# Transformer block with two gated mixing branches and a gated feed-forward layer

A Trainium2 kernel in Tile, and a series of changes to it. Each change is traced through the code, then its result is given.

The kernel normalises the input in column pieces, projects it, runs a delta-rule branch and an attention branch over eight heads, gates and merges both, and ends with a gated feed-forward layer. Products with the weights are made on TensorE from high and low float32r halves, three matmuls per pair, and most of the large late ones run as seven-stage quadrant recursions in `wino_steps`. ScalarE and VectorE evacuate PSUM, and with GpSimd they split operands and combine quadrants, while `nc.sync` loads weights and spills intermediates to DRAM tensors. Tiles come from tagged pools such as `wp`, `slab`, `xp` and `lp`; a tile takes a slot of its tag at its first write and gives it back after its last reader. Data dependencies and the order of first writes within each tag order the engines, and generators such as `branch_plain` and `wino_steps` set the order in which the code writes the interleaved phases.

## The inputs

The reference program's inputs, by name, type and shape:

~~~text
x: float32 [1, 1024, 1024]
meta_tokens: float32 [16, 1024]
norm_mix_gain: float32 [1, 1024]
w_in: float32 [1, 1024, 11280]
conv_q: float32 [1, 4, 1024]
conv_k: float32 [1, 4, 1024]
conv_v: float32 [1, 4, 2048]
dn_a_log: float32 [1, 8]
dn_dt_bias: float32 [1, 8]
dn_out_norm_gain: float32 [1, 256]
sb_q_norm_gain: float32 [1, 128]
sb_k_norm_gain: float32 [1, 128]
w_branch_dn: float32 [1, 2048, 1024]
w_branch_sb: float32 [1, 1024, 1024]
w_out: float32 [1, 1024, 1024]
norm_ffn_gain: float32 [1, 1024]
w_ffn_in: float32 [1, 1024, 5632]
w_ffn_out: float32 [1, 2816, 1024]
~~~

## The kernel

This version passes the check below. Parts that the changes do not touch are left out, as marked.

~~~python
from contextlib import ExitStack
import numpy as np
import concourse.bass as bass
import concourse.tile as tile
from concourse import mybir
from concourse.masks import make_identity
F32 = mybir.dt.float32
R32 = mybir.dt.float32r
AF = mybir.ActivationFunctionType
ALU = mybir.AluOpType
AX = mybir.AxisListType
P = 128
D = 1024
KT = D // P
S = 1024
NM = 16
T = S + NM
NC = S // P
H = 8
DFF = 2816
NF = DFF // P
EPS = 1e-6
NK0 = 2
HSC = float(128 ** -0.5)
CONV_CHUNKS = ((0, 348), (344, 350), (690, 350))
FULL_CHUNKS = ((0, 348), (348, 346), (694, 346))
REAL_CHUNKS = ((NM, 512), (NM + 512, 512))
PIECES = ((0, 400), (400, 384), (784, 256))
def bc(ap, shape):
    return ap.broadcast_to(shape)
def build(tc, ctx, hT, w_mix, w_ab, w_bd, w_bs, w_o, w_fi, w_fo, small, adt, outT):
    nc = tc.nc
    PS = bass.MemoryType.PSUM
    DR = bass.MemoryType.DRAM
    cp = ctx.enter_context(tc.tile_pool(name="cp", bufs=1))
    wp = ctx.enter_context(tc.tile_pool(name="wp", bufs=2))
    slab = ctx.enter_context(tc.tile_pool(name="slab", bufs=16))
    dram = ctx.enter_context(tc.tile_pool(name="dram", bufs=1, space=DR))
    dramr = ctx.enter_context(tc.tile_pool(name="dramr", bufs=3, space=DR))
    ps_st = ExitStack()
    psp = ps_st.enter_context(tc.tile_pool(name="psp", bufs=3, space=PS))
    def pool(name, bufs, side=None):
        st = ExitStack()
        return st.enter_context(tc.tile_pool(name=name, bufs=bufs, side=side, reuse_waits="tile")), st
    def pj():
        return psp.tile([P, 512], F32, tag="pj", name="pj", bufs=3)
    def ptr():
        return psp.tile([P, 512], F32, tag="ptr", name="ptr", bufs=2)
    def pch():
        return psp.tile([P, 512], F32, tag="pch", name="pch", bufs=2)
    def pout():
        return psp.tile([P, 512], F32, tag="pout", name="pout", bufs=1)
    ident = cp.tile([P, P], F32, name="ident")
    make_identity(nc, ident)
    ones = cp.tile([P, P], F32, name="ones")
    nc.gpsimd.memset(ones, 1.0)
    nhalf = cp.tile([P, 32], F32, name="nhalf")
    nc.gpsimd.memset(nhalf, -0.5)
    def pow_nhalf(out, in_):
        n = in_.shape[-1]
        nc.gpsimd.tensor_tensor(out, in_, nhalf[: in_.shape[0], :n], op=ALU.pow)
    sm = cp.tile([P, 148], F32, name="sm")
# ... lines 63 to 68 left out
    gffn = sm[:, 140:148]
    ad = cp.tile([P, 16], F32, name="ad")
    nc.sync.dma_start(ad, adt.partition_broadcast(P))
    def load_w(src):
        wr = wp.tile([P, KT, P], F32, name="wr")
        nc.sync.dma_start(wr, src.rearrange("p (k c) -> p k c", c=P))
        wh = wp.tile([P, KT, P], R32, name="wh")
        wl = wp.tile([P, KT, P], R32, name="wl")
        nc.scalar.copy(wh, wr)
        nc.vector.tensor_tensor(wl, wr, wh.bitcast(F32), op=ALU.subtract)
        return wh, wl
    def mm3(ps, pairs):
        n = 3 * len(pairs)
        i = 0
        for (ah, al, bh, bl) in pairs:
            for (u, v) in ((ah, bh), (ah, bl), (al, bh)):
                nc.tensor.matmul(ps, u, v, start=(i == 0), stop=(i == n - 1))
                i += 1
    def projs(tiles, src, chunks):
        xh, xl = src
        for ci, (s, n) in enumerate(chunks):
            for (wh, wl), evac, m in tiles:
                ps = pj()
                mm3(ps[:m, :n], [(wh[:, k, :m], wl[:, k, :m], xh[k][:, s:s + n], xl[k][:, s:s + n])
                                 for k in range(KT)])
                evac(ci, ps[:m, :n], s, n)
    def proj(w, src, chunks, evac):
        projs([(w, evac, P)], src, chunks)
    rows_d = dram.tile([3, 9, H, P], F32, name="rows_d")
    odn_d = dram.tile([2 * H, P, S], F32, name="odn_d")
    osb_d = dram.tile([H, P, S], F32, name="osb_d")
    zs_d = dram.tile([2 * H, P, S], F32, name="zs_d")
    kt_d = dram.tile([H, P, T], F32, name="kt_d")
    kd_d = dram.tile([H, P, NC, P], F32, name="kd_d")
    tt_d = dram.tile([H, P, S], F32, name="tt_d")
    da_d = dram.tile([H, P, S], F32, name="da_d")
    h2_d = dram.tile([KT, P, S], F32, name="h2_d")
    act_d = dram.tile([NF, P, S], F32, name="act_d")
    gate_d = dram.tile([2 * KT, P, S], F32, name="gate_d")
    xh = [slab.tile([P, T], R32, tag="s", name=f"xh{k}") for k in range(KT)]
    xl = [slab.tile([P, T], R32, tag="s", name=f"xl{k}") for k in range(KT)]
# ... lines 110 to 112 left out
    p0 = p0ctx.enter_context(tc.tile_pool(name="p0", bufs=1))
    for pi, (s, n) in enumerate(PIECES):
        hx = p0.tile([P, KT, n], F32, name=f"hx{pi}")
# ... lines 116 to 118 left out
        if pi == 0:
            war = cp.tile([P, KT, 16], F32, name="war")
            nc.sync.dma_start(war, w_ab.rearrange("p (k c) -> p k c", c=16))
            wah = cp.tile([P, KT, 16], R32, name="wah")
            nc.scalar.copy(wah, war)
            wal = cp.tile([P, KT, 16], R32, name="wal")
            nc.vector.tensor_tensor(wal, war, wah.bitcast(F32), op=ALU.subtract)
            wk0 = [load_w(w_mix[8 + h]) for h in range(NK0)]
    def sums(pi):
        s, n = PIECES[pi]
        hx = hxs[pi]
        offs = [0] if pi == 0 else []
        o = NM if pi == 0 else 0
        while o < n:
            offs.append(o)
            o += P
        nj = len(offs)
        sq = p0.tile([P, KT, 400], F32, name="sq")
        for k in range(KT):
            if k % 2 == 0:
                nc.scalar.activation(sq[:, k, :n], hx[:, k], AF.Square)
            else:
                nc.vector.tensor_tensor(sq[:, k, :n], hx[:, k], hx[:, k], op=ALU.mult)
        for w in (4, 2, 1):
            nc.vector.tensor_tensor(sq[:, 0:w, :n], sq[:, 0:w, :n], sq[:, w:2 * w, :n], op=ALU.add)
        pss = ptr()
        for j, o in enumerate(offs):
            nc.tensor.matmul(pss[:, j:j + 1], sq[:, 0, o:o + P], ones[:, 0:1], start=True, stop=True)
        rr = p0.tile([P, 4], F32, name="rr", bufs=2)
        nc.vector.tensor_scalar(out=rr[:, :nj], in0=pss[:, :nj], scalar1=1.0 / D, scalar2=EPS,
                                op0=ALU.mult, op1=ALU.add)
        pow_nhalf(rr[:, :nj], rr[:, :nj])
        prow = ptr()
        for j, o in enumerate(offs):
            w = NM if pi == 0 and j == 0 else P
            nc.tensor.matmul(prow[:, o:o + w], bc(rr[:w, j:j + 1], (w, P)), ident[:w, :w], start=True, stop=True)
        return prow
    def norm(pi, prow):
        s, n = PIECES[pi]
        hx = hxs[pi]
        for k in range(KT):
            nc.vector.scalar_tensor_tensor(hx[:, k], hx[:, k], gmix[:, k:k + 1], prow[:, :n],
                                           op0=ALU.mult, op1=ALU.mult)
            nc.scalar.copy(xh[k][:, s:s + n], hx[:, k])
            (nc.gpsimd if k % 3 == 0 else nc.vector).tensor_tensor(
                xl[k][:, s:s + n], hx[:, k], xh[k][:, s:s + n].bitcast(F32), op=ALU.subtract)
# ... lines 165 to 172 left out
    bias = sml.tile([P, 9, H, 2], F32, name="bias")
    beta = sml.tile([P, 9, H], F32, name="beta")
    nbe = sml.tile([P, 9, H], F32, name="nbe")
    ekd = sml.tile([P, 9, H], F32, name="ekd")
    egl = sml.tile([P, 9, H], F32, name="egl")
    ttm = sml.tile([NM, H, NM], F32, name="ttm")
    dtm = sml.tile([NM, H, NM], F32, name="dtm")
# ... lines 180 to 182 left out
    def chain(*gens):
        for g in gens:
            yield from g
    def merge(*gens):
        gens = list(gens)
        while gens:
            for g in list(gens):
                if next(g, merge) is merge:
                    gens.remove(g)
    blk = dnc.tile([P, 8], F32, name="blk")
# ... lines 193 to 196 left out
    id16 = dnc.tile([P, 16], F32, name="id16")
    nc.vector.tensor_reduce(out=id16, in_=ident.rearrange("p (b i) -> p i b", i=16), axis=AX.X, op=ALU.add)
    blk2 = dnc.tile([P, 2], F32, name="blk2")
    nc.vector.tensor_reduce(out=blk2, in_=blk.rearrange("p (k two) -> p two k", two=2), axis=AX.X, op=ALU.add)
    m16 = dnc.tile([P, 32], F32, name="m16")
# ... lines 202 to 204 left out
    def gates(n):
        for _ in range(n):
            j = next(gi)
            spill_tile(72 + j, gate_d[j], False)
            yield
    def spill_tile(m, dst, silu):
        w = load_w(w_mix[m])
        def ev(ci, ps, s, n):
            gt = gp.tile([P, 512], F32, name="gt")
            nc.scalar.activation(gt, ps, AF.Sigmoid)
            if silu:
                nc.vector.tensor_tensor(gt, gt, ps, op=ALU.mult)
            nc.sync.dma_start(dst[:, ci * 512:(ci + 1) * 512], gt)
        proj(w, xn, REAL_CHUNKS, ev)
    def conv_evac(y, m):
        def ev(ci, ps, s, n):
            o = s if ci == 0 else s + 4
            e = s + n
            nc.scalar.activation(y[:, o:e], ps[:, o - s:n], AF.Copy, scale=cw[:, m, 3:4])
            for j in (2, 1, 0):
                sh = 3 - j
                oo = max(o, sh)
                nc.vector.scalar_tensor_tensor(y[:, oo:e], ps[:, oo - s - sh:n - sh], cw[:, m, j:j + 1],
                                               y[:, oo:e], op0=ALU.mult, op1=ALU.add)
            sg = gp.tile([P, 512], F32, tag="gt", name="sg")
            nc.scalar.activation(sg[:, :e - o], y[:, o:e], AF.Sigmoid)
            nc.vector.tensor_tensor(y[:, o:e], y[:, o:e], sg[:, :e - o], op=ALU.mult)
        return ev
    def conv_tile(y, m):
        proj(load_w(w_mix[m]), xn, CONV_CHUNKS, conv_evac(y, m))
    def tokview(t):
        return t.rearrange("p (n t) -> p n t", t=P)
    full = p1.tile([P, P], F32, name="full")
    nc.gpsimd.affine_select(out=full, in_=ones, pattern=[[1, P]], compare_op=ALU.is_ge,
                            fill=0.0, base=0, channel_multiplier=-1)
    suf = p1.tile([P, P], F32, name="suf")
    nc.gpsimd.affine_select(out=suf, in_=ones, pattern=[[-1, P]], compare_op=ALU.is_gt,
                            fill=0.0, base=0, channel_multiplier=1)
    loc = p1.tile([P, P], F32, name="loc")
    nc.gpsimd.tensor_copy(loc, full)
    nc.gpsimd.memset(loc[0:64, 64:128], 0.0)
    b2m = p1.tile([P, P], F32, name="b2m")
# ... lines 247 to 250 left out
    abT = p1.tile([16, T], F32, name="abT")
    def ev_ab(ci, ps, s, n):
        nc.scalar.copy(abT[:, s:s + n], ps)
    yk0 = [ap_.tile([P, T], F32, name="yk", bufs=4) for h in range(NK0)]
# ... lines 255 to 260 left out
    ab = p1.tile([P, 9, 16], F32, name="ab")
# ... lines 262 to 265 left out
    a = p1.tile([P, 9, H], F32, name="a")
    nc.vector.tensor_tensor(a, ab[:, :, 0:8], bc(ad[:, 8:16].unsqueeze(1), sh), op=ALU.add)
    nab = p1.tile([P, 9, H], F32, name="nab")
    nc.vector.scalar_tensor_tensor(nab, a, -1.0, a, op0=ALU.mult, op1=ALU.min)
    e = p1.tile([P, 9, H], F32, name="e")
    nc.scalar.activation(e, nab, AF.Exp)
    u = p1.tile([P, 9, H], F32, name="u")
# ... lines 273 to 275 left out
    u2 = p1.tile([P, 9, H], F32, name="u2")
    nc.vector.tensor_tensor(u2, u, u, op=ALU.mult)
    lnu = p1.tile([P, 9, H], F32, name="lnu")
# ... lines 279 to 284 left out
    na = p1.tile([P, 8], F32, name="na")
    nc.scalar.activation(na, ad[:, 0:8], AF.Exp)
    nc.vector.tensor_scalar(out=na, in0=na, scalar1=-1.0, scalar2=None, op0=ALU.mult)
    g = p1.tile([P, 9, H], F32, name="g")
# ... lines 289 to 296 left out
    def pgv(j):
        return pg[:, j * 72:(j + 1) * 72].rearrange("p (n h) -> p n h", h=H)
    gl = p1.tile([P, 72], F32, name="gl")
# ... lines 300 to 302 left out
    eg = p1.tile([P, 9, H], F32, name="eg")
# ... lines 304 to 310 left out
    rws = p1.tile([72, 3, P], F32, name="rws")
    nc.scalar.copy(rws, prw[:72, 0:384].rearrange("p (a b) -> p a b", b=P))
    nc.sync.dma_start(rows_d.rearrange("a n h t -> (n h) a t"), rws)
    growm = p1.tile([NM, H, NM], F32, name="growm")
    nc.sync.dma_start(growm, rows_d[0, 8, :, 0:NM].partition_broadcast(NM))
    browm = p1.tile([NM, H, NM], F32, name="browm")
# ... lines 317 to 325 left out
    def keys_a(h):
        if h < NK0:
            yk = yk0[h]
        else:
            yk = ap_.tile([P, T], F32, name="yk", bufs=4)
            conv_tile(yk, 8 + h)
        kT = ap_.tile([P, NC, P], F32, name="kT")
        so = ap_.tile([P, 9], F32, name="so")
        nc.gpsimd.memset(so[:, 8:9], 0.0)
        sq = ap_.tile([P, P], F32, name="sqx", bufs=1)
# ... lines 336 to 346 left out
        rk = ap_.tile([P, 9], F32, name="rk")
# ... lines 348 to 350 left out
    def keys_a2(h):
# ... lines 352 to 354 left out
        rkr = ap_.tile([9, P], F32, name="rkr")
        nc.scalar.copy(rkr, prk[:9, :P])
        rkd = dramr.tile([T], F32, name="rkd")
        nc.sync.dma_start(rkd[0:NM].unsqueeze(0), rkr[8:9, 0:NM])
        nc.sync.dma_start(rkd[NM:T].rearrange("(n t) -> n t", t=P), rkr[0:8, :])
        rkrow = ap_.tile([P, T], F32, name="rowx")
# ... lines 361 to 364 left out
        se = ap_.tile([P, NC], F32, name="se")
# ... lines 366 to 368 left out
    def keys_b(h):
        yk = kst[h]
        gr = ap_.tile([P, NC, P], F32, name="gr")
        nc.sync.dma_start(gr, rows_d[0, 0:NC, h, :].partition_broadcast(P))
        lt = ap_.tile([P, NC, P], F32, name="lt")
# ... lines 374 to 390 left out
        cmpd = ap_.tile([P, 9, 16], F32, name="cmpd")
        nc.gpsimd.memset(cmpd[:, 8, :], 0.0)
        nc.vector.tensor_tensor(cmpd[:16, 8, :], pm[:16, 0:16], dtm[:, h, :], op=ALU.mult)
        tmp = ap_.tile([P, NC, 8, 16], F32, name="tmp", bufs=1)
# ... lines 395 to 398 left out
        ld = dramr.tile([8, 16 * 144], F32, name="ld")
        nc.sync.dma_start(ld.rearrange("b (j f) -> (b j) f", j=16), cmpd.rearrange("p n i -> p (n i)"))
        lrep = ap_.tile([P, 16, 9, 16], F32, name="lrep")
# ... lines 402 to 405 left out
    def keys_c(h):
        lt, lrep = kst[h]
        X = ap_.tile([P, 9, 16], F32, name="X")
        nc.vector.tensor_copy(X, bc(id16.unsqueeze(1), (P, 9, 16)))
        for j in range(15):
            w = 15 - j
            pr = ap_.tile([P, 9, 16], F32, name="pr", bufs=1)
# ... lines 413 to 416 left out
        t32 = ap_.tile([P, NC, 32], F32, name="t32")
# ... lines 418 to 421 left out
    tmf = ap_.tile([P, NC, P], F32, name="tmf", bufs=1)
    ttu = ap_.tile([P, NC, 64], F32, name="ttu", bufs=1)
    for t_ in (tmf, ttu):
        nc.gpsimd.memset(t_, 0.0)
    BL = [slice(32 * b, 32 * b + 32) for b in range(4)]
    lo, up = slice(0, 64), slice(64, P)
    def keys_c2(h):
        lt, t32 = kst.pop(h)
        tm, tu = tmf, ttu
        def ps32(t, n):
            return t[:, 32 * n:32 * n + 32]
        def vw(t, w=32):
            return t.rearrange("p (n t) -> p n t", t=w)
# ... lines 435 to 438 left out
        m32 = ap_.tile([P, NC, 32], F32, name="m32")
# ... lines 440 to 444 left out
        xm = ap_.tile([P, NC, 32], F32, name="xm")
# ... lines 446 to 459 left out
        x32 = ap_.tile([P, NC, 32], F32, name="x32")
# ... lines 461 to 476 left out
        x64 = ap_.tile([P, NC, 64], F32, name="x64")
# ... lines 478 to 484 left out
    def dn_conv(h, js):
        for j in js:
            if (h, j) not in ycv:
                ycv[h, j] = cv.tile([P, T], F32, name=f"y{j}")
                conv_tile(ycv[h, j], h if j == 0 else 16 + 2 * h + j - 1)
    zi = iter(range(2 * H))
    def zgate(n):
        for _ in range(n):
            j = next(zi)
            spill_tile(32 + j, zs_d[j], True)
# ... lines 495 to 514 left out
    def dn_prep(h):
        kt = dp.tile([P, T], F32, name="kt")
        nc.sync.dma_start(kt, kt_d[h])
        tm = dq.tile([P, NC, P], F32, name="tm")
        nc.sync.dma_start(tm.rearrange("p n t -> p (n t)"), tt_d[h])
        da = dq.tile([P, NC, P], F32, name="da")
        nc.sync.dma_start(da.rearrange("p n t -> p (n t)"), da_d[h])
        er = dq.tile([P, NC, P], F32, name="er")
# ... lines 523 to 528 left out
        sqq = dq.tile([P, S], F32, name="sqx")
# ... lines 530 to 533 left out
        cq = dp.tile([P, 8], F32, name="cq")
# ... lines 535 to 537 left out
        cq2 = dp.tile([P, 8], F32, name="cq2")
        nc.gpsimd.tensor_tensor(cq2, cq, cq, op=ALU.mult)
        qd = dp.tile([P, NC, P], F32, name="qd")
        nc.gpsimd.tensor_tensor(qd, tokview(yq[:, NM:]), er, op=ALU.mult)
        ka = dq.tile([P, NC, 2, P], F32, name="ka")
        mt = dp.tile([P, NC, 2, P], F32, name="mt")
# ... lines 544 to 565 left out
        kdm = dp.tile([NM, P], F32, name="kdm", bufs=1)
        nc.vector.tensor_scalar(out=kdm, in0=pm[:16, 0:128], scalar1=ekd[:16, 8, h:h + 1], scalar2=None,
                                op0=ALU.mult)
        vbm = dp.tile([NM, 256], F32, name="vbm", bufs=1)
# ... lines 570 to 576 left out
        Sst = dp.tile([P, 256], F32, name="S", bufs=3)
        nc.vector.tensor_copy(Sst, ps0[:, 0:256])
        vb = dp.tile([P, NC, 256], F32, name="vb")
# ... lines 580 to 589 left out
    def dn_scan(h):
        ks, Sst, vb, qd, mt, cq, cq2 = dst_.pop(h)
        for hf in range(2):
            osb = dp.tile([P, 4, 256], F32, name="osb")
            so = dp.tile([P, 4], F32, name="so")
            for j in range(4):
# ... lines 596 to 598 left out
                rt = dp.tile([P, 256], F32, name="rt")
                nc.vector.scalar_tensor_tensor(rt, pks[:, 0:256], nbe[:, n, h:h + 1], vb[:, n, :],
                                               op0=ALU.mult, op1=ALU.add)
                if n < NC - 1:
                    pds = pch()
                    nc.tensor.matmul(pds[:, 0:256], mt[:, n, 0, :], rt, start=True, stop=True)
                    S2 = dp.tile([P, 256], F32, name="S", bufs=3)
# ... lines 606 to 615 left out
            f = dp.tile([P, 4], F32, name="f")
# ... lines 617 to 624 left out
            for v in range(2):
                zt = dp.tile([P, 512], F32, name="zt")
# ... lines 627 to 637 left out
    sr, sr_st = pool("sr", 1, "right")
    def split_pool(dst_h, dst_l, src):
        nc.scalar.copy(dst_h, src)
        nc.vector.tensor_tensor(dst_l, src, dst_h.bitcast(F32), op=ALU.subtract)
    sst = {}
    def sb_prep(h):
        sx = sl_[0] if h % 2 else sr
        qh = sx.tile([P, S], R32, name="qh")
        ql = sx.tile([P, S], R32, name="ql")
        kh = sx.tile([P, T], R32, name="kh")
        kl = sx.tile([P, T], R32, name="kl")
        w = load_w(w_mix[56 + h])
        ky = sr.tile([P, T], F32, name="ky")
        sqk = sr.tile([P, T], F32, name="sqk")
        def ev_k(ci, ps, s, n):
            nc.scalar.copy(ky[:, s:s + n], ps)
            nc.scalar.activation(sqk[:, s:s + n], ps, AF.Square)
# ... lines 655 to 660 left out
        rk = sr.tile([P, 9], F32, name="rk")
# ... lines 662 to 665 left out
        sqq = sr.tile([P, T], F32, name="sqk")
        def ev_q(ci, ps, s, n):
            c = slice(ci * 512, (ci + 1) * 512)
            nc.scalar.activation(sqq[:, c], ps, AF.Square)
            nc.scalar.activation(qh[:, c], ps, AF.Copy, scale=sbqg)
            nc.vector.scalar_tensor_tensor(ql[:, c], ps, sbqg, qh[:, c].bitcast(F32),
                                           op0=ALU.mult, op1=ALU.subtract)
# ... lines 673 to 675 left out
        rkr = sr.tile([9, P], F32, name="rkr")
        nc.scalar.copy(rkr, prk[:9, :P])
        rkd = dramr.tile([T], F32, name="rkd")
        nc.sync.dma_start(rkd[0:NM].unsqueeze(0), rkr[8:9, 0:NM])
        nc.sync.dma_start(rkd[NM:T].rearrange("(n t) -> n t", t=P), rkr[0:8, :])
        rkrow = sr.tile([P, T], F32, name="rkrow")
# ... lines 682 to 687 left out
        cq = sx.tile([P, 8], F32, name="cq")
# ... lines 689 to 691 left out
        ncq = sx.tile([P, 8], F32, name="ncq")
# ... lines 693 to 696 left out
        vy = sl_[0].tile([P, T], F32, name="vy")
        def ev_v(ci, ps, s, n):
            nc.scalar.copy(vy[:, s:s + n], ps)
# ... lines 700 to 702 left out
    def sb_att(h):
        sl = sl_[0]
        qh, ql, kh, kl, vy, cq, ncq = sst.pop(h)
        vh = sl.tile([P, 9, P], R32, name="vh")
        vl = sl.tile([P, 9, P], R32, name="vl")
# ... lines 708 to 718 left out
        for pr in range(NC // 2 - 1, -1, -1):
            nb = 2 * pr + 2
            wth = sl.tile([P, 9, 2, P], R32, name="wth")
            wtl = sl.tile([P, 9, 2, P], R32, name="wtl")
            for half in range(2):
                i = 2 * pr + half
                K = NM + P * (i + 1)
                nch = -(-K // 512)
                step = (-(-K // nch) + 1) // 2 * 2
                spt = sl.tile([P, T], F32, name="spt", bufs=3)
                kpt = sl.tile([P, T + 2], F32, name="kpt", bufs=2)
# ... lines 730 to 770 left out
            ot = sl.tile([P, 256], F32, name="ot", bufs=2)
# ... lines 772 to 785 left out
    Q = ("11", "12", "21", "22")
    HS = (slice(0, 512), slice(512, 1024))
    def quad(q):
        return 4 * (q[0] == "2"), HS[q[1] == "2"]
    def sub(out, a, b, eng=None):
        (eng or nc.vector).tensor_tensor(out, a, b, op=ALU.subtract)
    def add(out, a, b, eng=None):
        (eng or nc.vector).tensor_tensor(out, a, b, op=ALU.add)
    def mul(out, a, b, eng=None):
        (eng or nc.vector).tensor_tensor(out, a, b, op=ALU.mult)
    def v4(t):
        return t.rearrange("p (a b) -> p a b", a=2)
    def ent(ts, k):
        return ts[k // 2][:, k % 2]
    def sblock(pool_, name):
        w_ = T if pool_ is slab else S
        return [[v4(pool_.tile([P, w_], R32, tag="s", name=f"{name}{i}{j}")[:, :1024]) for j in range(2)]
                for i in range(2)]
    def split2(b, i, src, eng=None):
        n = src.shape[1]
        hi, lo_ = b[i]
        nc.scalar.copy(hi[:, :n], src)
        sub(lo_[:, :n], src, hi[:, :n].bitcast(F32), eng)
    def split_of(ts, kh, name, pool_=None, eng=None):
        b = sblock(pool_ or slab, name)
        for i, t in enumerate(ts):
            split2(b, i, t[:, :min(2, kh - 2 * i)], eng)
        return b
    wsn = [0]
    def w_split(src):
        n = src.shape[1]
        wsn[0] += 1
        t = wp.tile([P, KT, P], R32, tag=("wh", "wl")[wsn[0] % 2], name="ws")
        hi, lo_ = t[:, 0:n], t[:, 4:4 + n]
        nc.scalar.copy(hi, src)
        sub(lo_, src, hi.bitcast(F32))
        return hi, lo_
    def mmw(ps, w, b, kh):
        n = 3 * kh
        i = 0
        for k in range(kh):
            bh, bl = (t[:, k % 2] for t in b[k // 2])
            for (x, y) in ((w[0][:, k], bh), (w[0][:, k], bl), (w[1][:, k], bh)):
                nc.tensor.matmul(ps, x, y, start=(i == 0), stop=(i == n - 1))
                i += 1
    mgp, mg_st = pool("mgp", 1, "right")
    tpr, tpr_st = pool("tpr", 2, "right")
    mg = {q: [v4(mgp.tile([P, S], F32, name=f"mg{q}{i}")) for i in range(2)] for q in Q}
    late = {}
    def branch_plain():
        bs = []
        for k in range(4):
            r = tpr.tile([P, S], F32, name="stg")
            nc.sync.dma_start(r, odn_d[k])
            hi = slab.tile([P, T], R32, tag="s", name="sh")[:, :S]
            nc.scalar.copy(hi, r)
            lo_ = slab.tile([P, T], R32, tag="s", name="sl")[:, :S]
            sub(lo_, r, hi.bitcast(F32))
            bs.append((hi, lo_))
        yield
        for m in range(KT):
            if "lp" in late:
                r = late["lp"].tile([P, S], F32, tag=f"u{m % 2}", name="wr").rearrange("p (k c) -> p k c", c=P)
            else:
                r = wp.tile([P, KT, P], F32, tag="wr", name="wr")
            nc.sync.dma_start(r[:, 0:4], w_bd[m, :, 0:512].rearrange("p (k c) -> p k c", c=P))
            w = w_split(r[:, 0:4])
            for h in range(2):
                ps = pj()
                mm3(ps, [(w[0][:, k], w[1][:, k], bs[k][0][:, HS[h]], bs[k][1][:, HS[h]]) for k in range(4)])
                nc.scalar.copy(ent(mg[("1" if m < 4 else "2") + str(h + 1)], m % 4), ps)
            yield
    pfn = [0]
    bn = [0]
    def bank(t):
        if "psf" not in late:
            bn[0] += t == "pb"
            return pj() if t == "pa" else (ptr, pch)[bn[0] % 2]()
        psf = late["psf"]
        return psf.tile([P, 512], F32, tag=t, name=t)
    def pf():
        pfn[0] += 1
        return bank(("pa", "pb")[pfn[0] % 2])
    def xt(i):
        return v4(late["xp"].tile([P, S], F32, tag=f"x{i}", name="x"))
    def wt(i):
        return late["lp"].tile([P, 2, 4, P], F32, tag=f"w{i}", name="w").rearrange("p a k c -> p a (k c)")
    BQ, AQ = ("11", "21", "12", "22"), ("11", "12", "21", "22")
    def g_load(bsrc, b0, asrc, a0, kh, bt, at, steps=range(4)):
        for bq, aq in [(BQ[i], AQ[i]) for i in steps]:
            if bsrc is not None:
                r, hs = b0 + kh * (bq[0] == "2"), HS[bq[1] == "2"]
                for i, t in enumerate(bt[bq]):
                    n = min(2, kh - 2 * i)
                    nc.sync.dma_start(t[:, :n], bsrc[r + 2 * i:r + 2 * i + n, :, hs].rearrange("k p s -> p k s"))
            m, k = 4 * (aq[0] == "2"), (a0 + kh * (aq[1] == "2")) * P
            for i, t in enumerate(at[aq]):
                nc.sync.dma_start(t[:, :, 0:kh * P],
                                  asrc[m + 2 * i:m + 2 * i + 2, :, k:k + kh * P].rearrange("m p x -> p m x"))
        return kh, bt, at
    def wino_steps(kh, B, A, evac, s2=None):
        gx = nc.gpsimd
        def stage(name, ws, b, tag):
            for p in range(4):
                w = w_split(ent(ws, p)[:, 0:kh * P].rearrange("p (k c) -> p k c", c=P))
                ps = bank(tag)
                mmw(ps, w, b, kh)
                evac(name, p, ps)
        def bop(f, o, a, b, eng=None):
            for i in range(2):
                n = min(2, kh - 2 * i)
                f(B[o][i][:, :n], B[a][i][:, :n], B[b][i][:, :n], eng)
        def aop(f, o, a, b, eng=None):
            for x, y, z in zip(o, a, b):
                f(x[:, :, 0:kh * P], y[:, :, 0:kh * P], z[:, :, 0:kh * P], eng)
        b11 = split_of(B["11"], kh, "b")
        stage("1", A["11"], b11, "pa")
        yield
        b21 = split_of(B["21"], kh, "b")
        stage("2", A["12"], b21, "pb")
        yield
        bop(sub, "11", "12", "11")
        bop(sub, "11", "22", "11")
        t2 = split_of(B["11"], kh, "b")
        s2 = s2 or [wp.tile([P, KT, P], F32, tag="wr", name="s2").rearrange("p (a k) c -> p a (k c)", a=2)
              for i in range(2)]
        aop(sub, A["11"], A["11"], A["21"], gx)
        aop(sub, s2, A["22"], A["11"], gx)
        stage("6", s2, t2, "pa")
        bop(sub, "21", "11", "21", gx)
        bop(sub, "12", "22", "12", gx)
        bop(sub, "11", "22", "11")
        aop(add, A["21"], A["21"], A["22"], gx)
        aop(sub, A["12"], A["12"], s2, gx)
        t3 = split_of(B["12"], kh, "b")
        stage("7", A["11"], t3, "pb")
        t4 = split_of(B["21"], kh, "b")
        stage("4", A["22"], t4, "pa")
        t1 = split_of(B["11"], kh, "b")
        b22 = split_of(B["22"], kh, "b")
        stage("5", A["21"], t1, "pb")
        stage("3", A["12"], b22, "pa")
    def wino(*args):
        merge(wino_steps(*args))
    def u_tiles():
        return [v4(late["lp"].tile([P, S], F32, tag=f"u{i}", name="u")) for i in range(2)]
    def accumulate(C, u, final):
        def evac(name, p, ps):
            up = ent(u, p)
            c = {q: ent(C[q], p) for q in Q}
            gx = nc.gpsimd
            if name == "1":
                nc.scalar.copy(up, ps)
                add(c["11"], c["11"], up, gx)
            elif name == "2":
                add(c["11"], c["11"], ps)
                final("11", p)
            elif name == "6":
                add(up, up, ps)
                add(c["12"], c["12"], up, gx)
            elif name == "7":
                add(up, up, ps)
                add(c["21"], c["21"], up, gx)
                add(c["22"], c["22"], up, gx)
            elif name == "4":
                sub(c["21"], c["21"], ps)
                final("21", p)
            elif name == "5":
                add(c["22"], c["22"], ps)
                add(c["12"], c["12"], ps)
                final("22", p)
            else:
                add(c["12"], c["12"], ps)
                final("12", p)
        return evac
    def gate(j, q, p):
        r, hs = quad(q)
        g_ = late["g"].tile([P, 512], F32, tag="g", name="g", bufs=late["n"])
        nc.sync.dma_start(g_, gate_d[j * KT + r + p, :, hs])
        return g_
    def gate_dn(q, p):
        c = ent(mg[q], p)
        mul(c, c, gate(0, q, p), nc.gpsimd if q == "21" else None)
    def sb_evac(u):
        v = []
        def gated(q, p, t, eng=None):
            mul(t, t, gate(1, q, p), eng)
            c = ent(mg[q], p)
            add(c, c, t, nc.gpsimd)
        def tmp():
            return late["g"].tile([P, 512], F32, tag="g", name="t", bufs=late["n"])
        def evac(name, p, ps):
            up = ent(u, p)
            gx = nc.gpsimd
            if name == "1":
                nc.scalar.copy(up, ps)
            elif name == "2":
                t = tmp()
                add(t, up, ps)
                gated("11", p, t)
            elif name == "6":
                add(up, up, ps)
            elif name == "7":
                if p % 2 == 0:
                    v.append(v4(wp.tile([P, KT, P], F32, tag="wr", name="v").rearrange("p k c -> p (k c)")))
                add(ent(v, p), up, ps)
            elif name == "4":
                t = tmp()
                sub(t, ent(v, p), ps)
                gated("21", p, t, gx)
            elif name == "5":
                add(ent(v, p), ent(v, p), ps)
                add(up, up, ps)
                gated("22", p, ent(v, p), gx)
            else:
                add(up, up, ps)
                gated("12", p, up)
        return evac
    def slots(bs, ws):
        return ({q: [xt(i) for i in s_] for q, s_ in zip(("11", "21", "12", "22"), bs)},
                {q: [wt(i) for i in s_] for q, s_ in zip(("11", "12", "21", "22"), ws)})
    B1, B2, B3, B4 = (0, 1), (2, 3), (4, 5), (6, 7)
    plain = branch_plain()
    next(plain)
    bt = {"11": [v4(slab.tile([P, T], F32, tag="s", name="b11r")[:, :S]) for i in range(2)]}
    at = {"11": [v4(tpr.tile([P, S], F32, name="stg")) for i in range(2)]}
    s2 = []
    merge(sb_att(H - 1))
    merge(next(plain) for _ in range(7))
    g_load(odn_d, 4, w_bd, 4, 3, bt, at, (0,))
    uw = [wp.tile([P, KT, P], F32, tag="wr", name="u").rearrange("p (a k) c -> p a (k c)", a=2) for i in range(2)]
    dn_a = wino_steps(3, bt, at, accumulate(mg, uw, lambda q, p: None), s2)
    next(dn_a)
    for st in (sl_st, gp_st):
        st.close()
    xp, xp_st = pool("xp", 1)
    lp, lp_st = pool("lp", 1)
    late.update(xp=xp, lp=lp)
    for bq, aq, i in (("21", "12", B2), ("12", "21", B3), ("22", "22", B4)):
        bt[bq] = [xt(k) for k in i]
        at[aq] = [wt(k) for k in i]
    s2 += [wt(k) for k in B1]
    g_load(odn_d, 4, w_bd, 4, 3, bt, at, (1, 2, 3))
    next(dn_a)
    merge(plain)
    merge(dn_a)
    ps_st.close()
    late["psf"] = ctx.enter_context(tc.tile_pool(name="psf", bufs=4, space=PS, reuse_waits="tile"))
    tpr_st.close()
    lg, lg_st = pool("lg", 1)
    late.update(g=lg, n=5)
    bt, wt_ = slots((B1, B2, B3, B4), (B1, B4, B3, B2))
    wino(*g_load(odn_d, 10, w_bd, 10, 3, bt, wt_), accumulate(mg, u_tiles(), gate_dn))
    bt, wt_ = slots((B1, B2, B3, B4), (B1, B2, B3, B4))
    wino(*g_load(osb_d, 0, w_bs, 0, 4, bt, wt_), sb_evac(u_tiles()))
    lg_st.close()
    lh, lh_st = pool("lh", 1)
    ssq = [lh.tile([P, 512], F32, name=f"ssq{i}") for i in range(2)]
    started = [False, False]
    h2 = {}
    h2t, wt_ = slots((B3, B2, B1, B4), (B1, B4, B3, B2))
    for q in ("11", "22", "21", "12"):
        r, hs = quad(q)
# ... lines 1049 to 1051 left out
    def h2_final(q, p):
        r, hs = quad(q)
        i = int(q[1]) - 1
        c = ent(h2[q], p)
        nc.sync.dma_start(h2_d[r + p, :, hs], c)
        if not started[i]:
            started[i] = True
            nc.scalar.activation(ssq[i], c, AF.Square)
        else:
            sq = lh.tile([P, 512], F32, name="sq2", bufs=1)
            nc.scalar.activation(sq, c, AF.Square)
            add(ssq[i], ssq[i], sq, nc.vector if p == 3 and q != "11" else nc.gpsimd)
    def norm2_sum(i):
        pss = pf()
        for j in range(4):
            nc.tensor.matmul(pss[:, j:j + 1], ssq[i][:, j * P:(j + 1) * P], ones[:, 0:1], start=True, stop=True)
        r2 = lh.tile([P, 4], F32, name="r2", bufs=2)
        nc.vector.tensor_scalar(out=r2, in0=pss[:, 0:4], scalar1=1.0 / D, scalar2=EPS, op0=ALU.mult, op1=ALU.add)
        pow_nhalf(r2, r2)
        return r2
    def norm2_row(r2):
        prow = pf()
        for j in range(4):
            nc.tensor.matmul(prow[:, j * P:(j + 1) * P], bc(r2[:, j:j + 1], (P, P)), ident, start=True, stop=True)
        return prow
    def norm2_scale(q, prow):
        for k in range(4):
            c = ent(h2[q], k)
            nc.vector.scalar_tensor_tensor(c, c, gffn[:, 4 * (q[0] == "2") + k:4 * (q[0] == "2") + k + 1], prow,
                                           op0=ALU.mult, op1=ALU.mult)
    first_half = {}
    def h2_next(q, p):
        h2_final(q, p)
        if q == "22":
            nc.scalar.activation(ent(h2[q], p), ent(h2[q], p), AF.Copy, scale=gffn[:, 4 + p:5 + p])
        if q == "22" and p == 2:
            first_half["r"] = norm2_sum(0)
        if q == "12" and p == 0:
            row = norm2_row(first_half["r"])
            for q_, n in (("11", "b11"), ("21", "b21")):
                norm2_scale(q_, row)
                first_half[n] = split_of(h2[q_], 4, n)
    wino(*g_load(None, 0, w_o, 0, 4, mg, wt_), accumulate(h2, u_tiles(), h2_next))
    b11, b21 = first_half["b11"], first_half["b21"]
    def product(w, b):
        ps = pf()
        mmw(ps, w, b, 4)
        return ps
    def load_raw(src, t):
        nc.sync.dma_start(t, src)
        return t.rearrange("p (k c) -> p k c", c=P)
    fst = {}
    LEAD = 4
    def raw_tile(j):
        if j < 0:
            return wp.tile([P, KT, P], F32, tag="wr", name="wr").rearrange("p k c -> p (k c)")
        return xp.tile([P, S], F32, tag=f"x{j}", name="x")
    def raw_pair(f):
        a, b = (2, 3) if f % 2 else (-1, -1)
        return load_raw(w_fi[f], raw_tile(a)), load_raw(w_fi[NF + f], raw_tile(b))
    def ffn_a(f):
        raw = (load_raw(w_fi[f], raw_tile(-1)),) if f < LEAD else raw_pair(f)
        w1, w2 = w_split(raw[0][:, 0:4]), w_split(raw[0][:, 4:8])
        ac = fw.tile([P, S], F32, name="ac", bufs=5)
        p1 = product(w1, b11)
        nc.scalar.copy(ac[:, HS[1]], p1)
        p2 = product(w2, b21)
        add(ac[:, HS[0]], ac[:, HS[1]], p2)
        fst[f] = (raw if f >= LEAD else None, ac)
    def ffn_b(f):
        raw, ac = fst.pop(f)
        rg, ru = raw or raw_pair(f)
        h0, h1 = HS
        def comb(op, a, b):
            r = fw.tile([P, 4, P], F32, tag="sc", name="sc", bufs=3)
            nc.gpsimd.tensor_tensor(r, a, b, op=op)
            return r
        def gate(hs, v):
            nc.scalar.activation(v, ac[:, hs], AF.Sigmoid)
            mul(ac[:, hs], ac[:, hs], v)
        a11, a12, a21, a22 = rg[:, 0:4], rg[:, 4:8], ru[:, 0:4], ru[:, 4:8]
        s1 = comb(ALU.add, a21, a22)
        w5 = w_split(s1)
        s2 = comb(ALU.subtract, s1, a11)
        w6 = w_split(s2)
        s4 = comb(ALU.subtract, a12, s2)
        w3 = w_split(s4)
        yield
        u, v, v2 = uv[0][:, f % 2], uv[1][:, 0], uv[1][:, 1]
        gate(h0, v)
        p5 = product(w5, t1)
        p3 = product(w3, b22)
        p6 = product(w6, t2)
        add(u, ac[:, h1], p6)
        add(ac[:, h1], u, p5)
        add(ac[:, h1], ac[:, h1], p3)
        gate(h1, v2)
        p4 = product(w_split(a22), t4)
        s3 = comb(ALU.subtract, a11, a21)
        p7 = product(w_split(s3), t3)
        add(u, u, p7)
        add(v, u, p5)
        mul(ac[:, h1], ac[:, h1], v)
        sub(u, u, p4)
        mul(ac[:, h0], ac[:, h0], u)
        nc.sync.dma_start(act_d[f], ac)
    mg_st.close()
    fw, fw_st = pool("fw", 1, "right")
    t1, t2 = sblock(slab, "t1"), sblock(slab, "t2")
    ffn_a(0)
    r2 = norm2_sum(1)
    ffn_a(1)
    row = norm2_row(r2)
    rows = lh.tile([P, 512], F32, name="rows")
    nc.scalar.copy(rows, row)
    norm2_scale("12", row)
    for k in range(4):
        mul(ent(h2["22"], k), ent(h2["22"], k), rows, nc.gpsimd)
    for f in range(2, LEAD):
        ffn_a(f)
    for st in (lh_st, lp_st):
        st.close()
    sl3, sl3_st = pool("sl3", 12)
    b22, t3, t4 = sblock(sl3, "b22"), sblock(sl3, "t3"), sblock(sl3, "t4")
    fb = ffn_b(0)
    next(fb)
    def each(f, o, a, b, dst, eng=None):
        for i in range(2):
            if f:
                f(h2[o][i], h2[a][i], h2[b][i], eng)
            split2(dst, i, h2[o][i], eng)
    each(sub, "11", "12", "11", t1)
    each(None, "22", None, None, b22, nc.gpsimd)
    each(sub, "11", "22", "11", t2)
    each(sub, "12", "22", "12", t3, nc.gpsimd)
    each(sub, "21", "11", "21", t4)
    uv = [xt(4), xt(5)]
    X1, X2, X3, X4, X5, X6, X7, X8 = ((6, 7), (8, 9), (2, 3), (10, 11), (0, 1), (12, 13), (4, 5), (14, 15))
    plan = ((0, 4, (X1, X2, X3, X4), (X5, X6, X7, X8)), (8, 4, (X3, X2, X1, X4), (X5, X8, X7, X6)),
            (16, 3, (X1, X2, X3, X4), (X5, X6, X7, X8)))
    def ft(n):
        return v4(late["fo"].tile([P, S], F32, tag=n, name=n))
    def fslots(gi, steps):
        f0, kh, bs, ws = plan[gi]
        tiles = [[xt(i) if i < 8 else ft(f"b{i}") for i in s_] for k in steps for s_ in (bs[k], ws[k])]
        bt = {BQ[k]: tiles[2 * j] for j, k in enumerate(steps)}
        at = {AQ[k]: tiles[2 * j + 1] for j, k in enumerate(steps)}
        g_load(act_d, f0, w_fo, f0, kh, bt, at, steps)
        return bt, at
# ... lines 1201 to 1213 left out
    def out_final(q, p):
        r, hs = quad(q)
        nc.sync.dma_start(outT[:, r + p, hs], ent(h3[q], p))
# ... lines 1217 to 1232 left out
    def mt(w):
        k, m = w.shape
        return np.ascontiguousarray(
            w.reshape(k // P, P, m // P, P).transpose(2, 1, 0, 3)).reshape(m // P, P, (k // P) * P)
# ... lines 1237 to 1243 left out
    def col(v):
        return v.reshape(-1, P).T
# ... lines 1246 to 1254 left out
TCOPT = dict(schedule_with_timeline_sim=True)
_ORDER = ("hT", "w_mix", "w_ab", "w_bd", "w_bs", "w_o", "w_fi", "w_fo", "small", "adt")
def _program(arrays):
    import concourse.bacc as bacc
    nc = bacc.Bacc("TRN2", target_bir_lowering=False, num_devices=1)
    args = [nc.dram_tensor(f"in_{n}_dram", arrays[n].shape, F32, kind="ExternalInput").ap() for n in _ORDER]
    out = nc.dram_tensor("out_0_dram", (P, KT, S), F32, kind="ExternalOutput").ap()
    with tile.TileContext(nc, **TCOPT) as tc, ExitStack() as ctx:
        build(tc, ctx, *args, out)
    return nc
def kernel(**inputs):
    from concourse.bass_utils import run_bass_kernel_spmd
    arrays = {k: np.ascontiguousarray(v) for k, v in _layout(inputs).items()}
    nc = _program(arrays)
    r = run_bass_kernel_spmd(nc, [{f"in_{k}_dram": v for k, v in arrays.items()}], core_ids=[0])
    o = np.asarray(r.results[0]["out_0_dram"])
    return np.ascontiguousarray(o.transpose(2, 1, 0)).reshape(1, S, D)
~~~

## The check

Each version is built for the chip and then run in the instruction-level simulator with its race detector on. The run must end, and the outputs must be finite and agree with the reference within bounds. A version can fail by a data race (a PSUM bank conflict among them), a semaphore race, a deadlock, NaN or inf, wrong values, a read of memory that it has not written, or a refusal by the build. The simulator fills memory that was never written with NaN and refuses most reads of bytes that still belong to an earlier tile. Tile gives a tile its slot at its first write; tiles of one tag take their slots in the order in which the code first writes them, while other ready work may be reordered; a deadlock over slots is found when the kernel is built.

## Change 1, to the kernel above

This one passes the check and is taken as given; a later change starts from it.

~~~diff
--- before.py
+++ after.py
@@ -1101,7 +1101,7 @@
         nc.sync.dma_start(t, src)
         return t.rearrange("p (k c) -> p k c", c=P)
     fst = {}
-    LEAD = 4
+    LEAD = 3
     def raw_tile(j):
         if j < 0:
             return wp.tile([P, KT, P], F32, tag="wr", name="wr").rearrange("p k c -> p (k c)")
@@ -1112,7 +1112,7 @@
     def ffn_a(f):
         raw = (load_raw(w_fi[f], raw_tile(-1)),) if f < LEAD else raw_pair(f)
         w1, w2 = w_split(raw[0][:, 0:4]), w_split(raw[0][:, 4:8])
-        ac = fw.tile([P, S], F32, name="ac", bufs=5)
+        ac = fw.tile([P, S], F32, name="ac", bufs=4)
         p1 = product(w1, b11)
         nc.scalar.copy(ac[:, HS[1]], p1)
         p2 = product(w2, b21)
@@ -1122,6 +1122,12 @@
         raw, ac = fst.pop(f)
         rg, ru = raw or raw_pair(f)
         h0, h1 = HS
+        def w_split3(src):
+            hi = fw.tile([P, 4, P], R32, tag="ws", name="wsh", bufs=6)
+            lo_ = fw.tile([P, 4, P], R32, tag="ws", name="wsl", bufs=6)
+            nc.scalar.copy(hi, src)
+            sub(lo_, src, hi.bitcast(F32))
+            return hi, lo_
         def comb(op, a, b):
             r = fw.tile([P, 4, P], F32, tag="sc", name="sc", bufs=3)
             nc.gpsimd.tensor_tensor(r, a, b, op=op)
~~~

## Change 2, on top of change 1

~~~diff
--- before.py
+++ after.py
@@ -831,7 +831,6 @@
     mgp, mg_st = pool("mgp", 1, "right")
     tpr, tpr_st = pool("tpr", 2, "right")
     mg = {q: [v4(mgp.tile([P, S], F32, name=f"mg{q}{i}")) for i in range(2)] for q in Q}
-    late = {}
     def branch_plain():
         bs = []
         for k in range(4):
@@ -844,10 +843,7 @@
             bs.append((hi, lo_))
         yield
         for m in range(KT):
-            if "lp" in late:
-                r = late["lp"].tile([P, S], F32, tag=f"u{m % 2}", name="wr").rearrange("p (k c) -> p k c", c=P)
-            else:
-                r = wp.tile([P, KT, P], F32, tag="wr", name="wr")
+            r = wp.tile([P, KT, P], F32, tag="wr", name="wr")
             nc.sync.dma_start(r[:, 0:4], w_bd[m, :, 0:512].rearrange("p (k c) -> p k c", c=P))
             w = w_split(r[:, 0:4])
             for h in range(2):
@@ -855,21 +851,26 @@
                 mm3(ps, [(w[0][:, k], w[1][:, k], bs[k][0][:, HS[h]], bs[k][1][:, HS[h]]) for k in range(4)])
                 nc.scalar.copy(ent(mg[("1" if m < 4 else "2") + str(h + 1)], m % 4), ps)
             yield
+    plain = branch_plain()
+    next(plain)
+    merge(sb_att(H - 1))
+    merge(plain)
+    for st in (sl_st, gp_st):
+        st.close()
+    ps_st.close()
+    psf = ctx.enter_context(tc.tile_pool(name="psf", bufs=4, space=PS, reuse_waits="tile"))
+    xp, xp_st = pool("xp", 1)
+    lp, lp_st = pool("lp", 1)
     pfn = [0]
-    bn = [0]
     def bank(t):
-        if "psf" not in late:
-            bn[0] += t == "pb"
-            return pj() if t == "pa" else (ptr, pch)[bn[0] % 2]()
-        psf = late["psf"]
         return psf.tile([P, 512], F32, tag=t, name=t)
     def pf():
         pfn[0] += 1
         return bank(("pa", "pb")[pfn[0] % 2])
     def xt(i):
-        return v4(late["xp"].tile([P, S], F32, tag=f"x{i}", name="x"))
+        return v4(xp.tile([P, S], F32, tag=f"x{i}", name="x"))
     def wt(i):
-        return late["lp"].tile([P, 2, 4, P], F32, tag=f"w{i}", name="w").rearrange("p a k c -> p a (k c)")
+        return lp.tile([P, 2, 4, P], F32, tag=f"w{i}", name="w").rearrange("p a k c -> p a (k c)")
     BQ, AQ = ("11", "21", "12", "22"), ("11", "12", "21", "22")
     def g_load(bsrc, b0, asrc, a0, kh, bt, at, steps=range(4)):
         for bq, aq in [(BQ[i], AQ[i]) for i in steps]:
@@ -883,7 +884,7 @@
                 nc.sync.dma_start(t[:, :, 0:kh * P],
                                   asrc[m + 2 * i:m + 2 * i + 2, :, k:k + kh * P].rearrange("m p x -> p m x"))
         return kh, bt, at
-    def wino_steps(kh, B, A, evac, s2=None):
+    def wino(kh, B, A, evac):
         gx = nc.gpsimd
         def stage(name, ws, b, tag):
             for p in range(4):
@@ -900,14 +901,12 @@
                 f(x[:, :, 0:kh * P], y[:, :, 0:kh * P], z[:, :, 0:kh * P], eng)
         b11 = split_of(B["11"], kh, "b")
         stage("1", A["11"], b11, "pa")
-        yield
         b21 = split_of(B["21"], kh, "b")
         stage("2", A["12"], b21, "pb")
-        yield
         bop(sub, "11", "12", "11")
         bop(sub, "11", "22", "11")
         t2 = split_of(B["11"], kh, "b")
-        s2 = s2 or [wp.tile([P, KT, P], F32, tag="wr", name="s2").rearrange("p (a k) c -> p a (k c)", a=2)
+        s2 = [wp.tile([P, KT, P], F32, tag="wr", name="s2").rearrange("p (a k) c -> p a (k c)", a=2)
               for i in range(2)]
         aop(sub, A["11"], A["11"], A["21"], gx)
         aop(sub, s2, A["22"], A["11"], gx)
@@ -925,10 +924,8 @@
         b22 = split_of(B["22"], kh, "b")
         stage("5", A["21"], t1, "pb")
         stage("3", A["12"], b22, "pa")
-    def wino(*args):
-        merge(wino_steps(*args))
     def u_tiles():
-        return [v4(late["lp"].tile([P, S], F32, tag=f"u{i}", name="u")) for i in range(2)]
+        return [v4(lp.tile([P, S], F32, tag=f"u{i}", name="u")) for i in range(2)]
     def accumulate(C, u, final):
         def evac(name, p, ps):
             up = ent(u, p)
@@ -965,7 +962,8 @@
         return g_
     def gate_dn(q, p):
         c = ent(mg[q], p)
-        mul(c, c, gate(0, q, p), nc.gpsimd if q == "21" else None)
+        mul(c, c, gate(0, q, p))
+    late = {}
     def sb_evac(u):
         v = []
         def gated(q, p, t, eng=None):
@@ -1005,36 +1003,13 @@
         return ({q: [xt(i) for i in s_] for q, s_ in zip(("11", "21", "12", "22"), bs)},
                 {q: [wt(i) for i in s_] for q, s_ in zip(("11", "12", "21", "22"), ws)})
     B1, B2, B3, B4 = (0, 1), (2, 3), (4, 5), (6, 7)
-    plain = branch_plain()
-    next(plain)
-    bt = {"11": [v4(slab.tile([P, T], F32, tag="s", name="b11r")[:, :S]) for i in range(2)]}
-    at = {"11": [v4(tpr.tile([P, S], F32, name="stg")) for i in range(2)]}
-    s2 = []
-    merge(sb_att(H - 1))
-    merge(next(plain) for _ in range(7))
-    g_load(odn_d, 4, w_bd, 4, 3, bt, at, (0,))
-    uw = [wp.tile([P, KT, P], F32, tag="wr", name="u").rearrange("p (a k) c -> p a (k c)", a=2) for i in range(2)]
-    dn_a = wino_steps(3, bt, at, accumulate(mg, uw, lambda q, p: None), s2)
-    next(dn_a)
-    for st in (sl_st, gp_st):
-        st.close()
-    xp, xp_st = pool("xp", 1)
-    lp, lp_st = pool("lp", 1)
-    late.update(xp=xp, lp=lp)
-    for bq, aq, i in (("21", "12", B2), ("12", "21", B3), ("22", "22", B4)):
-        bt[bq] = [xt(k) for k in i]
-        at[aq] = [wt(k) for k in i]
-    s2 += [wt(k) for k in B1]
-    g_load(odn_d, 4, w_bd, 4, 3, bt, at, (1, 2, 3))
-    next(dn_a)
-    merge(plain)
-    merge(dn_a)
-    ps_st.close()
-    late["psf"] = ctx.enter_context(tc.tile_pool(name="psf", bufs=4, space=PS, reuse_waits="tile"))
+    bt, wt_ = slots((B1, B2, B3, B4), (B1, B2, B3, B4))
+    wt_["11"] = [v4(tpr.tile([P, S], F32, name="stg")) for i in range(2)]
+    wino(*g_load(odn_d, 4, w_bd, 4, 3, bt, wt_), accumulate(mg, u_tiles(), lambda q, p: None))
     tpr_st.close()
     lg, lg_st = pool("lg", 1)
     late.update(g=lg, n=5)
-    bt, wt_ = slots((B1, B2, B3, B4), (B1, B4, B3, B2))
+    bt, wt_ = slots((B3, B2, B1, B4), (B1, B4, B3, B2))
     wino(*g_load(odn_d, 10, w_bd, 10, 3, bt, wt_), accumulate(mg, u_tiles(), gate_dn))
     bt, wt_ = slots((B1, B2, B3, B4), (B1, B2, B3, B4))
     wino(*g_load(osb_d, 0, w_bs, 0, 4, bt, wt_), sb_evac(u_tiles()))
@@ -1137,11 +1112,11 @@
             mul(ac[:, hs], ac[:, hs], v)
         a11, a12, a21, a22 = rg[:, 0:4], rg[:, 4:8], ru[:, 0:4], ru[:, 4:8]
         s1 = comb(ALU.add, a21, a22)
-        w5 = w_split(s1)
+        w5 = w_split3(s1)
         s2 = comb(ALU.subtract, s1, a11)
-        w6 = w_split(s2)
+        w6 = w_split3(s2)
         s4 = comb(ALU.subtract, a12, s2)
-        w3 = w_split(s4)
+        w3 = w_split3(s4)
         yield
         u, v, v2 = uv[0][:, f % 2], uv[1][:, 0], uv[1][:, 1]
         gate(h0, v)
~~~

The change finishes `branch_plain` before one unsplit `wino`, opens `psf`, `xp` and `lp` earlier, and moves three `ffn_b` splits to `w_split3`. Two things are to be checked: whether `fw` with six `ws` buffers fits in SBUF beside the pools still open, and whether the `wr`, `stg`, `x` and `w` tiles of the reordered passes get slots whose earlier readers come first.

At `fw, fw_st = pool("fw", 1, "right")` the pools `mgp`, `tpr` and `lg` are closed. The printed pools still open hold per partition: `wp` 24 KiB (three tags, two 4 KiB buffers), `slab` 65 KiB, `xp` 32 KiB, `lp` 40 KiB (eight `w` and two `u` tags), `lh` 8.1 KiB, `cp` 3.3 KiB, in sum 172.4 KiB. `fw` adds four `ac` of 4 KiB, three `sc` and six `ws` of 2 KiB, 34 KiB. The total of 206.4 KiB is under the 208 KiB that the SBUF page of the Trainium skill leaves usable, and within 0.1 KiB of the 206.3 KiB that the printed pools already took before this change while `mgp` and `lg` were open.

Each `wr` tile of `branch_plain` is read by its own step's `w_split`, and `merge(plain)` ends before `wino` writes `s2`; `u_tiles()` lives in `lp`. The four early `stg` tiles are read by a copy and a `sub` that precede the loads into `wt_["11"]`. The replaced `w0` and `w1` tiles are never written and take no slot.

The second pass puts `"11"` in `x4`, `x5` and `"12"` in `x0`, `x1`. Every such tag's previous tile is last read inside the first `wino`, which needs nothing that a later pass writes, so every slot comes free.

Verdict: it passes the check.

Result: the version passed the check.

## Change 3, to the kernel above

~~~diff
--- before.py
+++ after.py
@@ -844,10 +844,7 @@
             bs.append((hi, lo_))
         yield
         for m in range(KT):
-            if "lp" in late:
-                r = late["lp"].tile([P, S], F32, tag=f"u{m % 2}", name="wr").rearrange("p (k c) -> p k c", c=P)
-            else:
-                r = wp.tile([P, KT, P], F32, tag="wr", name="wr")
+            r = wp.tile([P, KT, P], F32, tag="wr", name="wr")
             nc.sync.dma_start(r[:, 0:4], w_bd[m, :, 0:512].rearrange("p (k c) -> p k c", c=P))
             w = w_split(r[:, 0:4])
             for h in range(2):
~~~

The change makes `branch_plain` load every weight tile into the `wr` tag of `wp`, including the one loaded after `lp` opens. Two things are to be checked: whether a `wr` slot can come free for that last tile while `uw` is live in `dn_a`, and whether the last `mg` entries are written by `plain` before `accumulate` adds to them.

The `wr` tag of `wp` has two buffers, and `uw` takes both: stage `"1"` writes them with `nc.scalar.copy(up, ps)`. They are used again by `add(up, up, ps)` in stages `"6"` and `"7"`, so neither is released before those stages. Seven plain steps run earlier; step m = 7 runs in `merge(plain)`, after stage `"2"`, and its load now needs a third `wr` slot.

Stage `"6"` cannot go ahead of that step. Before `psf` exists, `bank("pa")` returns `pj()`, and tiles of one tag are first written in code order, so stage `"6"` stands behind the two `pj` tiles of m = 7. Those are written by `mm3` from `w_split(r[:, 0:4])`, which needs the load. The load waits for `uw`, `uw` for stage `"6"`, stage `"6"` for the `pj` tiles, and these for the load.

As for `mg`, m = 7 writes plane 3 of `"21"` and `"22"`, which `accumulate` first touches in stage `"7"`, later in the code; that order is right. But `dn_a` stands still, its `x2`, `x3`, `x5` to `x7` and `w0` to `w7` stay held, and the next `g_load` cannot fill them.

Verdict: it deadlocks.

Result: the version deadlocked.

~~~text
DeadlockException: Deadlock detected!
Tile x_16757 (needed by I-16775, InstDMACopy from kernel.py::877) is waiting for a slot of tag 'x2' of pool 'xp' (bufs=1); all of that tag's slots are held by x_16270.
Tile x_16758 (needed by I-16776, InstDMACopy from kernel.py::877) is waiting for a slot of tag 'x3' of pool 'xp' (bufs=1); all of that tag's slots are held by x_16271.
Tile w_16765 (needed by I-16777, InstDMACopy from kernel.py::880) is waiting for a slot of tag 'w6' of pool 'lp' (bufs=1); all of that tag's slots are held by w_16280.
Tile w_16766 (needed by I-16778, InstDMACopy from kernel.py::880) is waiting for a slot of tag 'w7' of pool 'lp' (bufs=1); all of that tag's slots are held by w_16281.
[cut]
~~~

## Change 4, to the kernel above

~~~diff
--- before.py
+++ after.py
@@ -831,7 +831,6 @@
     mgp, mg_st = pool("mgp", 1, "right")
     tpr, tpr_st = pool("tpr", 2, "right")
     mg = {q: [v4(mgp.tile([P, S], F32, name=f"mg{q}{i}")) for i in range(2)] for q in Q}
-    late = {}
     def branch_plain():
         bs = []
         for k in range(4):
@@ -844,10 +843,7 @@
             bs.append((hi, lo_))
         yield
         for m in range(KT):
-            if "lp" in late:
-                r = late["lp"].tile([P, S], F32, tag=f"u{m % 2}", name="wr").rearrange("p (k c) -> p k c", c=P)
-            else:
-                r = wp.tile([P, KT, P], F32, tag="wr", name="wr")
+            r = wp.tile([P, KT, P], F32, tag="wr", name="wr")
             nc.sync.dma_start(r[:, 0:4], w_bd[m, :, 0:512].rearrange("p (k c) -> p k c", c=P))
             w = w_split(r[:, 0:4])
             for h in range(2):
@@ -856,6 +852,7 @@
                 nc.scalar.copy(ent(mg[("1" if m < 4 else "2") + str(h + 1)], m % 4), ps)
             yield
     pfn = [0]
+    late = {}
     bn = [0]
     def bank(t):
         if "psf" not in late:
@@ -965,7 +962,7 @@
         return g_
     def gate_dn(q, p):
         c = ent(mg[q], p)
-        mul(c, c, gate(0, q, p), nc.gpsimd if q == "21" else None)
+        mul(c, c, gate(0, q, p))
     def sb_evac(u):
         v = []
         def gated(q, p, t, eng=None):
@@ -1011,7 +1008,7 @@
     at = {"11": [v4(tpr.tile([P, S], F32, name="stg")) for i in range(2)]}
     s2 = []
     merge(sb_att(H - 1))
-    merge(next(plain) for _ in range(7))
+    merge(next(plain) for _ in range(6))
     g_load(odn_d, 4, w_bd, 4, 3, bt, at, (0,))
     uw = [wp.tile([P, KT, P], F32, tag="wr", name="u").rearrange("p (a k) c -> p a (k c)", a=2) for i in range(2)]
     dn_a = wino_steps(3, bt, at, accumulate(mg, uw, lambda q, p: None), s2)
~~~

The change always loads `branch_plain` weights into `wr`, runs six instead of seven steps before `dn_a`, moves the `late` definition, and puts all `gate_dn` multiplies on VectorE. Two things are to be checked: whether the `mg` entries that `dn_a` accumulates into are written by `plain` first, and whether the two remaining `wr` tiles can get slots while `uw` is live.

Six steps write the `mg` planes for m = 0 to 5; m = 6 and 7 write planes 2 and 3 of `"21"` and `"22"` in `merge(plain)`. Stages `"1"` and `"2"` of `dn_a`, which come earlier, add only into `c["11"]`, written by m = 0 to 3. The adds into `c["21"]` and `c["22"]` begin in stage `"7"`, behind `merge(plain)` in the code. The order of the values is right.

`wr` has two buffers, both taken by `uw` at stage `"1"` and used until `add(up, up, ps)` of stages `"6"` and `"7"`. The load of m = 6 therefore waits for stages `"6"` and `"7"`. Stage `"6"` takes its banks from `pj()`, since `psf` is not yet open, and first writes within a tag follow code order, so it stands behind the four `pj` tiles of m = 6 and 7. The first of those needs `w_split(r[:, 0:4])` of m = 6, hence the load that has no slot.

The circle is closed with two `wr` slots of two held. `dn_a` never frees `x2`, `x3`, `x5` to `x7` or its `w` tiles, so the following pass's loads into them wait as well.

Verdict: it deadlocks.

Result: the version deadlocked.

~~~text
DeadlockException: Deadlock detected!
Tile x_16757 (needed by I-16775, InstDMACopy from kernel.py::877) is waiting for a slot of tag 'x2' of pool 'xp' (bufs=1); all of that tag's slots are held by x_16237.
Tile x_16758 (needed by I-16776, InstDMACopy from kernel.py::877) is waiting for a slot of tag 'x3' of pool 'xp' (bufs=1); all of that tag's slots are held by x_16238.
Tile w_16765 (needed by I-16777, InstDMACopy from kernel.py::880) is waiting for a slot of tag 'w6' of pool 'lp' (bufs=1); all of that tag's slots are held by w_16247.
Tile w_16766 (needed by I-16778, InstDMACopy from kernel.py::880) is waiting for a slot of tag 'w7' of pool 'lp' (bufs=1); all of that tag's slots are held by w_16248.
[cut]
~~~

## Change 5, to the kernel above

~~~diff
--- before.py
+++ after.py
@@ -831,7 +831,6 @@
     mgp, mg_st = pool("mgp", 1, "right")
     tpr, tpr_st = pool("tpr", 2, "right")
     mg = {q: [v4(mgp.tile([P, S], F32, name=f"mg{q}{i}")) for i in range(2)] for q in Q}
-    late = {}
     def branch_plain():
         bs = []
         for k in range(4):
@@ -856,6 +855,7 @@
                 nc.scalar.copy(ent(mg[("1" if m < 4 else "2") + str(h + 1)], m % 4), ps)
             yield
     pfn = [0]
+    late = {}
     bn = [0]
     def bank(t):
         if "psf" not in late:
@@ -965,7 +965,7 @@
         return g_
     def gate_dn(q, p):
         c = ent(mg[q], p)
-        mul(c, c, gate(0, q, p), nc.gpsimd if q == "21" else None)
+        mul(c, c, gate(0, q, p))
     def sb_evac(u):
         v = []
         def gated(q, p, t, eng=None):
@@ -1011,7 +1011,7 @@
     at = {"11": [v4(tpr.tile([P, S], F32, name="stg")) for i in range(2)]}
     s2 = []
     merge(sb_att(H - 1))
-    merge(next(plain) for _ in range(7))
+    merge(next(plain) for _ in range(6))
     g_load(odn_d, 4, w_bd, 4, 3, bt, at, (0,))
     uw = [wp.tile([P, KT, P], F32, tag="wr", name="u").rearrange("p (a k) c -> p a (k c)", a=2) for i in range(2)]
     dn_a = wino_steps(3, bt, at, accumulate(mg, uw, lambda q, p: None), s2)
~~~

The change moves the `late` definition below `branch_plain`, runs six instead of seven plain steps before `dn_a`, and puts all `gate_dn` multiplies on VectorE. Two things are to be checked: whether `late` is bound before `branch_plain` first reads it, and whether the two remaining plain steps get slots under `u0` and `u1` of `lp` and write their `mg` entries before `dn_a` adds to them.

`late` is a local of `build` that `branch_plain` looks up at each m step. The new `late = {}` stands below `pfn = [0]`, ahead of `plain = branch_plain()`, and the first `next(plain)` stops at the `yield` before the m loop. The name is bound at every lookup. Steps m = 0 to 5 see an empty dictionary and use `wr`; `late.update(xp=xp, lp=lp)` precedes `merge(plain)`, so m = 6 and 7 use `u0` and `u1`.

Each of those tags has one buffer and no earlier user: `uw` lies in `wp`, and `u_tiles()` is first called for the next pass. The two instructions of `w_split` read the tile and free it. Both `wr` slots stay with `uw`, and nobody else asks for one in `dn_a`, since `s2` comes from `wt`. The four `pj` tiles of the two steps go through three slots, each freed by its `nc.scalar.copy`.

The steps write planes 2 and 3 of `mg["21"]` and `mg["22"]`. Stages `"1"` and `"2"` add only into `c["11"]`, complete after m = 3; `c["21"]` and `c["22"]` are first added to in stage `"7"`, after `merge(plain)`. `gate_dn` keeps its operands and only moves to VectorE.

Verdict: it passes the check.

Result: the version passed the check.

## Change 6, on top of change 5

~~~diff
--- before.py
+++ after.py
@@ -831,6 +831,7 @@
     mgp, mg_st = pool("mgp", 1, "right")
     tpr, tpr_st = pool("tpr", 2, "right")
     mg = {q: [v4(mgp.tile([P, S], F32, name=f"mg{q}{i}")) for i in range(2)] for q in Q}
+    late = {}
     def branch_plain():
         bs = []
         for k in range(4):
@@ -843,10 +844,7 @@
             bs.append((hi, lo_))
         yield
         for m in range(KT):
-            if "lp" in late:
-                r = late["lp"].tile([P, S], F32, tag=f"u{m % 2}", name="wr").rearrange("p (k c) -> p k c", c=P)
-            else:
-                r = wp.tile([P, KT, P], F32, tag="wr", name="wr")
+            r = wp.tile([P, KT, P], F32, tag="wr", name="wr")
             nc.sync.dma_start(r[:, 0:4], w_bd[m, :, 0:512].rearrange("p (k c) -> p k c", c=P))
             w = w_split(r[:, 0:4])
             for h in range(2):
~~~

The change adds an earlier `late = {}` and makes `branch_plain` take every weight tile from `wr`, including the two loaded after `lp` opens. Two things are to be checked: whether those two `wr` tiles can get slots while `uw` still awaits later stages of `dn_a`, and whether the second `late = {}` leaves every reader with the dictionary that `late.update` fills.

After the six plain steps `uw` takes two `wr` tiles, and `wr` has two buffers in `wp`. Stage `"1"` writes them, and stages `"6"` and `"7"` still read and write them through `add(up, up, ps)`, so both slots are held across the second `next(dn_a)` and across `merge(plain)`. There m = 6 asks for a `wr` slot to load its weights, and m = 7 for another.

Those slots need stages `"6"` and `"7"` to finish. Stage `"6"` is tagged `"pa"`, which is `pj()` while `psf` is absent. First writes of `pj` go in code order, so its banks come after the two of m = 6 and the two of m = 7. The banks of m = 6 are written by `mm3` on the result of `w_split(r[:, 0:4])`, which waits for the load, which waits for `uw`. No step of this circle can move, and `dn_a` keeps `x2`, `x3`, `x5` to `x7` and its `w` tiles, which the next `g_load` needs.

Both `late = {}` lines bind one local variable, and nothing fills the first dictionary. `bank`, `xt`, `wt`, `gate` and `sb_evac` run after the second line and see what `late.update` fills; that place holds.

Verdict: it deadlocks.

Result: the version deadlocked.

~~~text
DeadlockException: Deadlock detected!
Tile x_16757 (needed by I-16775, InstDMACopy from kernel.py::878) is waiting for a slot of tag 'x2' of pool 'xp' (bufs=1); all of that tag's slots are held by x_16237.
Tile x_16758 (needed by I-16776, InstDMACopy from kernel.py::878) is waiting for a slot of tag 'x3' of pool 'xp' (bufs=1); all of that tag's slots are held by x_16238.
Tile w_16765 (needed by I-16777, InstDMACopy from kernel.py::881) is waiting for a slot of tag 'w6' of pool 'lp' (bufs=1); all of that tag's slots are held by w_16247.
Tile w_16766 (needed by I-16778, InstDMACopy from kernel.py::881) is waiting for a slot of tag 'w7' of pool 'lp' (bufs=1); all of that tag's slots are held by w_16248.
[cut]
~~~
